# A change to a kernel

A Trainium2 kernel in raw Bass. Each change is traced through the code before it is run; then its result is given, and at the end why.

## The inputs

From the reference program:

~~~python
D_MODEL = 1024
BATCH = 1
SEQ = 512
DEPTH = 2
DEC_BATCH = 1
DEC_SEQ = 32
PAST_LEN = 1024
CHUNK = 64
N_EVEN = (DEPTH + 1) // 2
N_ODD = DEPTH // 2
D_A = D_MODEL // 2
D_B = D_MODEL // 2
CONV_A_WIDTH = 31
POOL_WINDOWS = (2, 4, 8, 16)
N_POOL_GROUPS = len(POOL_WINDOWS)
D_POOL_GROUP = D_B // N_POOL_GROUPS
POOL_BUF = max(POOL_WINDOWS) - 1
D_IN_EVEN = 2 * D_A + D_B
D_C = D_MODEL
CONV_C_WIDTH = 3
PEER_HEADS = 8
PEER_NKEYS = 128
PEER_EXPERTS = PEER_NKEYS * PEER_NKEYS
PEER_TOPK = 16
PEER_DQ = 256
PEER_DHALF = PEER_DQ // 2
PEER_BLOCK = 128
N_MOD = 6
EPS = 1e-6
kernel_name = 'hybrid_conv_pool_peer_stream_step'
~~~

The reference program's inputs, by name, type and shape:

~~~text
x_prompt: float32 [1, 512, 1024]
x_sample: float32 [1, 32, 1024]
state_conv_a: float32 [1, 1, 30, 512]
state_pool_b: float32 [1, 1, 15, 512]
state_conv_c: float32 [1, 1, 2, 1024]
c_prompt: float32 [1, 1024]
c_sample: float32 [1, 1024]
norm_mix_g: float32 [2, 1024]
norm_ffn_g: float32 [2, 1024]
w_ada: float32 [2, 1024, 6144]
b_ada: float32 [2, 6144]
w_in_even: float32 [1, 1024, 1536]
dw_a: float32 [1, 31, 512]
db_a: float32 [1, 512]
ln_a_g: float32 [1, 512]
ln_a_b: float32 [1, 512]
w_pool: float32 [1, 4, 128, 128]
pool_scale: float32 [1, 512]
w_out_even: float32 [1, 1024, 1024]
w_in_odd: float32 [1, 1024, 3072]
dw_c: float32 [1, 3, 1024]
w_out_odd: float32 [1, 1024, 1024]
peer_wq: float32 [2, 1024, 2048]
peer_k1: float32 [2, 8, 128, 128]
peer_k2: float32 [2, 8, 128, 128]
peer_u: float32 [2, 16384, 1024]
peer_v: float32 [2, 16384, 1024]
final_g: float32 [1024]
~~~

## The kernel

This version passes the check below. Parts that the changes do not touch are left out, as marked.

~~~python
from contextlib import ExitStack, contextmanager
import numpy as np
import concourse.bass as bass
from concourse import mybir
ALU = mybir.AluOpType
ACT = mybir.ActivationFunctionType
AX = mybir.AxisListType
F32 = mybir.dt.float32
F16 = mybir.dt.float16
U32 = mybir.dt.uint32
P = 128
D = 1024
KD = D // P
LAYERS = 2
NP_, NS_ = 512, 32
T = NP_ + NS_
# ... lines 17 to 19 left out
KA = DA // P
# ... lines 21 to 23 left out
HEADS, NKEYS, TOPK = 8, 128, 16
# ... lines 25 to 29 left out
PAIRS = 4
U_SCALE, W_SCALE = 32.0, 16.0
GROUPS = NKEYS // 4
BODIES = GROUPS // 2
AHEAD = GROUPS
SUB = 8
# ... lines 36 to 47 stand in the diff
EARLY = 4
FIRST_SLOTS = (0, 2, 1, 3)
# ... lines 50 to 57 left out
ODD_ORDER = (2, 3, 4, 5, 0, 1)
EA_PAD, EB_PAD, EC_PAD = WA - 1, PB, WC - 1
EA_W, EB_W, EC_W = T + 2 * EA_PAD, T + 2 * EB_PAD, T + 2 * EC_PAD
# ... lines 61 to 71 left out
    def at(self, ahead=0):
# ... lines 73 to 92 left out
class Walk:
# ... lines 94 to 97 left out
        (self.act if reader == "act" else self.dve).n += n
        return self.use.n - 1
# ... lines 100 to 111 stand in the diff
    for tile in ROUTE:
        for i in range(SPAN[tile]):
            for j in range(4):
                block[m, j] = n
# ... lines 116 to 133 left out
TURN_NO = {_t: ROUTE.index(_t) + 1 for _t in ROUTE}
# ... lines 135 to 147 left out
def place(u):
    return PAIR_OF[u]
# ... lines 150 to 166 left out
FIRST_USES = POOL_AT + KA + 1
def _schedule():
    use = act = 0
    pairs = [u % (PAIRS - 1) for u in range(FIRST_USES)]
# ... lines 171 to 197 left out
def build(nc, xT, vectors, state_a, state_b, state_c, w_pool, keys, whole_w, split_w, U, V,
          out_y, out_ap, out_as, out_bp, out_bs, out_cp, out_cs, gates_dram, act_dram, x_dram):
    with ExitStack() as ctx:
        def sb(name, shape, dt=F32):
            return ctx.enter_context(nc.sbuf_tensor(name, shape, dt))
        def sem(name):
            return ctx.enter_context(nc.semaphore(name))
        X = sb("X", [P, KD, T])
        H = sb("H", [P, KD, T])
        ACCF = sb("ACC", [P, KD * T])
        ACC = ACCF[:, :].rearrange("p (k t) -> p k t", k=KD)
# ... lines 209 to 214 left out
        ident = sb("ident", [P, P])
        iota = sb("iota", [P, TOPK])
        pairs = sb("pairs", [P, P, 2], F16)
        mod = sb("mod", [P, LAYERS, 6 * KD, 2])
        scale = sb("scale", [P, LAYERS, 2, KD, 2])
        stat = sb("stat", [P, 3, T])
# ... lines 221 to 227 stand in the diff
            v = arena[:, at:at + n]
            if dt is not F32:
                v = v.bitcast(dt)
            names = "abcd"[:len(shape)]
            if len(shape) > 1:
                sizes = {k: s for k, s in zip(names, shape)}
                v = v.rearrange(f"p ({' '.join(names)}) -> p {' '.join(names)}", **sizes)
            return v
# ... lines 236 to 244 left out
        EA = part(0, KA, EA_W)
        EB = part(2416, KA, EB_W)
        CONV = part(4712, KA, EB_W)
# ... lines 248 to 250 left out
        PT = part(12448, 2, KA, EB_W)
        ada_at = [part(7008, SLOT), part(12448, SLOT), ring[:, 1, :], ring[:, 3, :],
                  H[:, :, :].rearrange("p k t -> p (k t)")[:, 0:SLOT], ring[:, 1, :], ring[:, 0, :]]
        taps = [home[:, i * P:(i + 1) * P] for home, n in (
            (part(17040, 8 * P), 8), (early[:, 1464:1464 + 4 * P], 4), (part(11104, 2 * P), 2), (taps_home, 2)) for i in range(n)]
        BG = part(0, KD, T)
# ... lines 257 to 268 stand in the diff
        ZT = part(8704 + QBUF * T, 4, NKEYS)
        QS = part(8704 + QBUF * T + 4 * NKEYS, NQ, NS_)
        V16 = arena[:, 14848:15872].rearrange("p (t h j k) -> p t h j k", t=4, h=HEADS, j=2)
        V5 = part(15872, 2, 2, TOPK)
# ... lines 273 to 289 left out
        GG = small[:, 400:528].rearrange("p (h k) -> p h k", h=HEADS)
        P8 = small[:, 528:656].bitcast(U32).rearrange("p (h k) -> p h k", h=HEADS)
        KEYS = small[:, 656:912].rearrange("p (j n) -> p j n", j=2)
        stage = ACCF[:, 0:4096].rearrange("p (s g t e) -> p s g t e", s=2, g=BODIES, t=BATCH)
        HM = [a.bitcast(F16).rearrange("p (s k t) -> p s k t", s=2, k=KD) for a in (ACCF[:, :], part(8768, KD * T))]
        X16 = X[:, :, :].rearrange("p k t -> p (k t)").bitcast(F16).rearrange("p (k n) -> p k n", k=KD)
        def h16(k, h, s):
# ... lines 297 to 305 stand in the diff
        vec_in, x_in, state_in, pool_in, keys_in = (sem(x) for x in "vec_in x_in state_in pool_in keys_in".split())
        mm_done = sem("mm_done")
        act_read = sem("act_read")
        dve_read = sem("dve_read")
        consts_made, pads_made, c_in = sem("consts_made"), sem("pads_made"), sem("c_in")
        ada_in = [sem(f"ada_in{i}") for i in range(7)]
        early_high, early_split = sem("early_high"), sem("early_split")
        rows_done, rows_read, turn_done, turn_read = (sem(x) for x in "rows_done rows_read turn_done turn_read".split())
        pooled, z_made, z_high = sem("pooled"), sem("z_made"), sem("z_high")
        c_sigmoid, cact_ready, mod_ready = sem("c_sigmoid"), sem("cact_ready"), sem("mod_ready")
        sq_ready, std_ready, xn_ready, h_ready = (sem(x) for x in "sq_ready std_ready xn_ready h_ready".split())
        glu_ready, conv_ready, centered, ln_sig, z_ready = (
            sem(x) for x in "glu_ready conv_ready centered ln_sig z_ready".split())
        shifted, exped, gates_ready = sem("shifted"), sem("exped"), sem("gates_ready")
        hot_ready, keys_found = sem("hot_ready"), sem("keys_found")
        g_written = [sem(f"g_written{i}") for i in range(2)]
        raw_in = [sem(f"raw_in{i}") for i in range(2)]
        high_made = [sem(f"high_made{i}") for i in range(2)]
        split = [sem(f"split{i}") for i in range(2)]
        act_stored = [sem(f"act_stored{i}") for i in range(2)]
        act_in = [sem(f"act_in{i}") for i in range(2)]
        x_stored, x_back = sem("x_stored"), sem("x_back")
        hm_high, hm_split = sem("hm_high"), sem("hm_split")
        h_high, h_split, wf_ready, w_high = sem("h_high"), sem("h_split"), sem("wf_ready"), sem("w_high")
# ... lines 330 to 336 stand in the diff
        g_in, w_ready = sem("g_in"), sem("w_ready")
        dve_step, pool_step, y_ready, y_out, state_out = (sem(x) for x in "dve_step pool_step y_ready y_out state_out".split())
        SEG = ((0, NP_, 0), (NP_, T, 1))
        mod_at = {"sh1": 0, "sc1": 1, "g1": 2, "sh2": 3, "sc2": 4, "g2": 5}
        CONSTS = 5
        MID = NP_ // 2
        COLS = (slice(0, MID), slice(MID, T))
        HALF_SEG = (((0, MID, 0),), ((MID, NP_, 0), (NP_, T, 1)))
        PASSES = ((0, 0), (0, 1), (1, 0))
        def ps(u, n=T):
            return PS[:, place(u), 0:n]
        def ps_row(u):
            return PS[:, place(u), AT_PS:AT_PS + T]
# ... lines 350 to 356 stand in the diff
            def load_ada(s):
                i, before = ada_buffer(s)
                if before is not None:
                    sp.wait_ge(rows_done, before + 1)
                sp.dma_start(ada_at[i], whole_w[s]).then_inc(ada_in[i], 16)
            def load_raw(lane, src, n):
                if n is not None:
                    sp.wait_ge(split[lane], n)
                sp.dma_start(raw[lane], src).then_inc(raw_in[lane], 16)
            def group_of(source, l, group):
                return source[l, group] if isinstance(group, int) else \
                    source[l, bass.ds(group, 1)].rearrange("o p n -> (o p) n")
# ... lines 369 to 375 stand in the diff
                        if n == 2:
                            load_raw(0, split_w[0], None)
                        load_ada(s)
                    sp.wait_ge(rows_done, FIRST_SLOTS.index(1) + 1)
# ... lines 380 to 383 left out
                    sp.wait_ge(hm_split, KD)
                    load_ada(EARLY + 2)
                    sp.wait_ge(split[1], 1)
# ... lines 387 to 401 left out
                else:
                    for i in range(IN_SLOTS[1] + 4):
                        if i < IN_SLOTS[1]:
                            src = split_w[7 + ODD_ORDER[i]]
                        elif i < IN_SLOTS[1] + 2:
                            src = whole_w[2 * ADA_SLOTS + 2 + i - IN_SLOTS[1]]
                        else:
                            src = split_w[7 + i - 2]
                        load_raw(i % 2, src, BEFORE[0][i % 2] + GROUPS + i // 2)
                    q_slot = 7 + IN_SLOTS[1] + 2
                sp.dma_start(keyT[:, :, :], keys[l]).then_inc(keys_in, 16)
                for h in range(2):
                    sp.wait_ge(dve_read, RESIDUAL[l][h])
                    sp.dma_start(x_dram.rearrange("p (k t) -> p k t", k=KD)[:, :, COLS[h]], X[:, :, COLS[h]]).then_inc(x_stored, 16)
                for lane in range(2):
# ... lines 417 to 422 stand in the diff
                    load_raw(lane, ahead_of, BEFORE[l][lane] + m // 2 + 1)
                def store_act(m):
                    sp.wait_ge(act_read, U_ACT[l] + BLOCK_AT[m, 3] + 1)
                    sp.dma_start(act_dram[:, m, :], ahead[:, m % 2, :, :].rearrange("p j t -> p (j t)")).then_inc(
                        act_stored[m % 2], 16)
# ... lines 428 to 434 stand in the diff
                    for i in range(SPAN[tile]):
                        u_turn(m)
# ... lines 437 to 442 left out
                for m in range(GROUPS - 2, GROUPS):
                    u_turn(m)
                    if m == GROUPS - 2:
                        for s in range(2):
                            sp.wait_ge(g_written[s], 16 * (l + 1) * NBATCH // 2)
# ... lines 448 to 457 stand in the diff
                sp.wait_ge(mm_done, U_USE[l] + U_USES)
                sp.dma_start(X[:, :, :].rearrange("p k t -> p (k t)"), x_dram).then_inc(x_back, 16)
                def next_g(body):
# ... lines 461 to 479 stand in the diff
                v_turn(BODIES - 2)
            for h in range(2):
                for i in range(4):
                    sp.wait_ge(y_ready, KD * h + 2 * i + 2)
                    sp.dma_start(out_y[:, 2 * i:2 * i + 2, COLS[h]], H[:, 2 * i:2 * i + 2, COLS[h]]).then_inc(y_out, 16)
            sp.wait_ge(y_out, 16 * 8)
            sp.wait_ge(state_out, 16 * 6)
        @block.tensor
        def _(pe):
# ... lines 489 to 503 left out
            def project(u, i, h, ks, start, stop, ready=None):
                for k in ks:
                    if ready is not None:
                        ready(k)
                    for c in range(2):
                        at = k * 512 + (2 * i + c) % 4 * P
                        for n, (pw, ph) in enumerate(PASSES):
                            mm = pe.matmul(ps_pair(u, h)[:, c, :], parts[i // 2][:, pw, at:at + P], Z16[:, ph, k, COLS[h]],
# ... lines 512 to 602 left out
            def queries(l):
# ... lines 604 to 607 left out
                for c in range(4, NQ):
# ... lines 609 to 612 left out
                    for k in range(KD):
                        for n, (pw, ph) in enumerate(PASSES):
                            for half in range(2):
                                mm = pe.matmul(ps_row(u)[:, COLS[half]], parts[lane][:, pw, k * 512 + c % 4 * P:k * 512 + (c % 4 + 1) * P],
# ... lines 617 to 622 left out
            def scores(l, c):
                u = begin("act")
                pe.wait_ge(act_read, Q_ACT[l] + QUERY_AT[c] + 1)
                for t in range(4):
                    mm = pe.matmul(PS[:, place(u), t * P:(t + 1) * P], QT[:, c % QBUF, t * P:(t + 1) * P], keyT[:, c, :],
                                   start=True, stop=True)
                mm.then_inc(mm_done, 1)
            def sample_scores(l):
                u = begin("act")
                pe.wait_ge(act_read, Q_ACT[l] + QUERY_AT[NQ - 1] + 1)
                for x in range(4):
                    for g in range(4):
                        c, at = 4 * g + x, g * NS_
# ... lines 636 to 647 stand in the diff
                for k in range(KD):
                    for n, (pu, ph) in enumerate(PASSES):
                        for half in range(2):
# ... lines 651 to 663 stand in the diff
                    b, e = 4 * half + i // 2, i % 2
                    for n in range(2):
                        mm = pe.matmul(ps(u, 1024)[:, i * P:(i + 1) * P], E2[:, buf, b, :, e], G1[:, buf, n, b, :, e],
                                       start=(n == 0), stop=(n == 1))
                mm.then_inc(mm_done, 1)
            def expert_chunk(lane, grp, c, halves, first=False, last=False):
                i = c // 2
                for j in range(4):
                    if c == 0 and 0 in halves:
                        pe.wait_ge(w_ready, wts.at(j + 1))
# ... lines 674 to 680 stand in the diff
            def v_group(lane, first=False):
                pe.wait_ge(split[lane], lanes[lane].at(1))
                for c in range(KD):
                    mm = expert_chunk(lane, lane, c, range(2), first)
                mm.then_inc(v_done, 1)
                wts.n += 4
                lanes[lane].n += 1
            def last_v_group(l):
                split_ready(1)
                def pair(i, h):
                    u = w.take("dve")
                    for c in range(2):
                        mm = expert_chunk(1, 1, 2 * i + c, (h,), last=True)
                    mm.then_inc(mm_done, 1)
                    last[place(u)] = ("dve", w.dve.at())
                for i in range(4):
# ... lines 697 to 703 stand in the diff
                    half_sums(2 * l + 1, 1, begin("dve"))
                wts.n += 4
            for l in range(LAYERS):
                if l == 0:
# ... lines 708 to 712 left out
                    column_sums(begin("dve"), H, range(KD), KD, sq_ready, 1).then_inc(mm_done, 1)
# ... lines 714 to 759 left out
                    for n, k in enumerate((0, 1, 3, 2)):
# ... lines 761 to 764 left out
                        for a, b, s in SEG:
                            mm = pe.matmul(ps(u_sum)[:, a:b], ones[:, :], CONV[:, k, a + s * EA_PAD:b + s * EA_PAD],
# ... lines 767 to 781 left out
                else:
# ... lines 783 to 788 left out
                    for i in range(4):
                        if i % 2 == 0:
                            split_ready(i // 2)
                        project(begin("dve"), i, 0, range(KD), True, True,
                                lambda k: pe.wait_ge(z_ready, KA + k + 1)).then_inc(mm_done, 1)
# ... lines 794 to 796 left out
                for tile in ROUTE:
                    for i in range(SPAN[tile]):
                        lane = m % 2
                        pe.wait_ge(split[lane], lanes[lane].at(1))
# ... lines 801 to 807 stand in the diff
                                gate_step((FIRST_BATCH[tile] + s // 2) % 2, s % 2)
                        lanes[lane].n += 1
                        m += 1
                for m in range(GROUPS - 2, GROUPS):
                    lane = m % 2
                    pe.wait_ge(split[lane], lanes[lane].at(1))
# ... lines 814 to 823 left out
        def _(act):
            w, lanes, cast = Walk(), (Count(), Count()), Count()
            def next_use():
                act.wait_ge(mm_done, w.use.at(1))
                return w.take("act")
# ... lines 829 to 899 left out
            for l in range(LAYERS):
# ... lines 901 to 1052 left out
                act.copy(S5, PS[:, place(u), 0:512].rearrange("p (x n) -> p x n", x=4)).then_inc(act_read, 1)
                def gelu(dst):
                    u = next_use()
                    act.activation(dst, ps_row(u), ACT.Gelu_apprx_tanh,
                                   scale=1.0 / U_SCALE).then_inc(act_read, 1)
                def room(m):
# ... lines 1059 to 1065 stand in the diff
                    act.activation(GT, ps(u)[:, 2 * P:3 * P], ACT.Copy, scale=W_SCALE).then_inc(act_read, 1)
                def take_gates(n, half):
# ... lines 1068 to 1071 left out
                    act.copy(stage[:, n % 2, :, SUB * half:SUB * (half + 1), :],
                             ps(u, 1024).rearrange("p (t g e) -> p g t e", t=SUB, e=8)).then_inc(act_read, 1)
                m = 0
                for tile in ROUTE:
                    for i in range(SPAN[tile]):
                        room(m)
# ... lines 1078 to 1084 stand in the diff
                            for s in gate_steps(tile, i, j):
                                take_gates(FIRST_BATCH[tile] + s // 2, s % 2)
# ... lines 1087 to 1129 left out
        def _(pool):
            steps = 0
            def link(ins):
                nonlocal steps
                steps += 1
                ins.then_inc(pool_step, 1)
                pool.wait_ge(pool_step, steps)
# ... lines 1137 to 1151 left out
            for l in range(LAYERS):
                if l:
                    pool.wait_ge(w_ready, NKEYS + 2)
                    pool.memset(EC[:, :, 0:EC_PAD], 0.0).then_inc(pads_made, 1)
                    pool.dma_start(EC[:, :, EC_PAD + NP_:2 * EC_PAD + NP_], state_c).then_inc(c_in, 16)
# ... lines 1157 to 1176 stand in the diff
            carried = [0]
            def next_use():
                dve.wait_ge(mm_done, w.use.at(1))
                return w.take("dve")
            def link(ins):
                ins.then_inc(dve_step, 1)
                step.n += 1
                settle(dve_step, step.at())
# ... lines 1185 to 1196 left out
            def half_inverse_root(norm, h, meanwhile=None):
                t, u = COLS[h], next_use()
                dve.tensor_scalar(stat[:, 0, t], ps_pair(u, h)[:, 0, :], 1.0 / D, EPS, ALU.mult, ALU.add).then_inc(dve_read, 1)
                if meanwhile is not None:
                    meanwhile()
                dve.wait_ge(half_root, 2 * norm + h + 1)
                link(dve.tensor_tensor(stat[:, 1, t], stat[:, 0, t], stat[:, 2, t], ALU.mult))
                link(dve.tensor_tensor(stat[:, 1, t], stat[:, 1, t], stat[:, 2, t], ALU.mult))
                link(dve.tensor_scalar(stat[:, 1, t], stat[:, 1, t], -0.5, 1.5, ALU.mult, ALU.add))
                link(dve.tensor_tensor(stat[:, 2, t], stat[:, 1, t], stat[:, 2, t], ALU.mult))
            def half_norm(norm, h, dst, meanwhile=None):
                half_inverse_root(norm, h, meanwhile)
                t, made = COLS[h], (2 * norm + h) * KD
                for k in range(KD):
                    dve.tensor_tensor(H[:, k, t], X[:, k, t], stat[:, 2, t], ALU.mult).then_inc(half_xn, 1)
                if norm % 2 == 0:
                    dve.wait_ge(x_stored, 16 * (norm + h + 1))
                for k in range(KD):
                    dve.wait_ge(half_mod, made + k + 1)
                    dve.tensor_copy(dst(0, k), H[:, k, t]).then_inc(h_high, 1)
                    dve.wait_ge(h_high, made + k + 1)
                    dve.tensor_tensor(dst(1, k), H[:, k, t], dst(0, k), ALU.subtract).then_inc(h_split, 1)
# ... lines 1219 to 1263 left out
            for l in range(LAYERS):
# ... lines 1265 to 1501 left out
                    if c % 4 == 3:
                        low(c // 4 % 2, U_SCALE)
# ... lines 1504 to 1512 stand in the diff
                def candidates(best, n):
                    link(dve.tensor_tensor(CAND[:, 0:n, :].rearrange("p h (a b) -> p h a b", a=TOPK),
                                           best[:, :, 0, :].unsqueeze(3).to_broadcast(shape(n)),
                                           best[:, :, 1, :].unsqueeze(2).to_broadcast(shape(n)), ALU.add))
# ... lines 1517 to 1544 left out
                def normalize(tile, n):
                    dve.wait_ge(exped, l * len(ROUTE) + TURN_NO[tile])
                    link(dve.tensor_reduce(ZS[:, 0:n], GG[:, 0:n, :], AX.X, ALU.add))
                    link(dve.reciprocal(RZ[:, 0:n], ZS[:, 0:n]))
# ... lines 1549 to 1557 stand in the diff
                    link(dve.tensor_copy(ROW_I, by_1))
                    link(dve.tensor_scalar(ROW_I, ROW_I, 2, None, ALU.logical_shift_right))
                    link(dve.tensor_copy(PART_A, ROW_I))
                    link(dve.scalar_tensor_tensor(out=PART_A, in0=PART_A, scalar=508.0, in1=by_1, op0=ALU.mult, op1=ALU.add))
                    link(dve.scalar_tensor_tensor(out=PART_A, in0=by_2, scalar=4.0, in1=PART_A, op0=ALU.mult, op1=ALU.add))
# ... lines 1563 to 1584 stand in the diff
                    one.then_inc(dve_step, 1)
                    step.n += 1
# ... lines 1587 to 1591 left out
                for tile in ROUTE:
# ... lines 1593 to 1595 left out
                    for i in range(SPAN[tile]):
# ... lines 1597 to 1600 left out
                            link(pick(0, n))
                        if i == (0 if tile == SAMPLE else 2):
# ... lines 1603 to 1623 stand in the diff
                        m += 1
# ... lines 1625 to 1631 stand in the diff
                def weights_low(group):
                    grp = group % 2
                    for j in range(4):
                        wf.n += 1
                        dve.wait_ge(w_high, wf.at())
                        dve.tensor_tensor(WT[:, grp, 1, j, :], AB[:, grp, j, :], WT[:, grp, 0, j, :], ALU.subtract).then_inc(
                            w_ready, 1)
                def final(ks, h):
                    for k in ks:
                        dve.scalar_tensor_tensor(out=H[:, k, COLS[h]], in0=X[:, k, COLS[h]], scalar=vecs("final_g")[:, k:k + 1],
# ... lines 1642 to 1682 stand in the diff
                    expert_pair(i, 0)
                if not last:
                    low(0, U_SCALE)
                for i in range(2, 4):
                    expert_pair(i, 0)
# ... lines 1688 to 1696 stand in the diff
                    final(range(2), 0)
                expert_pair(3, 1)
                if last:
                    final(range(2, KD), 0)
                dve.wait_ge(dve_read, w.dve.at())
            half_inverse_root(3, 1)
            final(range(KD), 1)
def kernel(**inputs):
# ... lines 1705 to 1731 left out
    split = [slots(w) for w in (x["w_in_even"][0], x["peer_wq"][0], x["w_in_odd"][0], x["peer_wq"][1])]
# ... lines 1733 to 1762 left out
~~~

## The check

Each version is built for the chip and then run in the instruction-level simulator with its race detector on. The run must end, and the outputs must be finite and agree with the reference within bounds. A version can fail by a data race, a semaphore race, a deadlock, NaN or inf, wrong values, a read of memory that it has not written, or a refusal by the build. The simulator fills memory that was never written with NaN and refuses most reads of bytes that still belong to an earlier tile.

## Change 1, to the kernel above

~~~diff
--- before.py
+++ after.py
@@ -36,12 +36,17 @@
 BATCH = 2 * SUB
 QBUF = 4
 SAMPLE = 4
-ROUTE = (SAMPLE, 0, 1, 2, 3)
-SPAN = {SAMPLE: 2, 0: 7, 1: 7, 2: 7, 3: 7}
-PICKS = NS_ * HEADS * TOPK // P
-V_HOMES = 4
-SUMS_FROM, SUMS_BY = 8, 2
-TILE_BATCHES = {t: 0 if t == SAMPLE else P // BATCH for t in ROUTE}
+OWN_TILE = 3
+ROUTE = (SAMPLE, OWN_TILE, 0, 1, 2)
+SPAN = {SAMPLE: 4, OWN_TILE: 5, 0: 7, 1: 7, 2: 7}
+OWN = 128
+OWN_AT = OWN_TILE * P
+OWN_SEG = slice(OWN_AT, OWN_AT + OWN)
+DENSE = T - OWN
+PICKS = HEADS * TOPK
+BLOCK = 4
+V_HOMES = 8
+TILE_BATCHES = {t: (NS_ if t == SAMPLE else P - OWN if t == OWN_TILE else P) // BATCH for t in ROUTE}
 NBATCH = sum(TILE_BATCHES.values())
 ADA_SLOTS, IN_SLOTS, OUT_SLOTS, Q_SLOTS = 12, (3, 6), 2, 4
 BEFORE = ((5, 4), (5 + GROUPS + 6, 4 + GROUPS + 6))
@@ -100,12 +105,18 @@
     def steps(self, act=0, dve=0):
         return (self.use, act + dve), (self.act, act), (self.dve, dve)
 def turn_group(tile):
-    return None if tile == SAMPLE else SPAN[tile] - 3
+    if TILE_BATCHES[tile] == 0:
+        return None
+    return SPAN[tile] - (3 if TILE_BATCHES[tile] == P // BATCH else 2)
 def gate_steps(tile, i, j):
-    if tile == SAMPLE:
-        return range(0)
+    if TILE_BATCHES[tile] < P // BATCH:
+        return range(j, j + 1) if TILE_BATCHES[tile] and i == SPAN[tile] - 1 else range(0)
     first = i - (SPAN[tile] - 2)
     return range(8 * first + 2 * j, 8 * first + 2 * j + 2) if first >= 0 else range(0)
+def dense_at(tile, b):
+    if tile == SAMPLE:
+        return NP_ - OWN + b * BATCH
+    return tile * P + b * BATCH
 def _u_phase():
     n = m = 0
     block, gate, turned = {}, {}, {}
@@ -221,7 +232,7 @@
         carrier = sb("carrier", [P, 4])
         arena = sb("arena", [P, 18176])
         taps_home = sb("taps", [P, 2 * P])
-        spare_home = sb("fold", [P, NS_])
+        spare_home = sb("which", [P, 1])
         def part(at, *shape, dt=F32):
             n = int(np.prod(shape))
             assert at + n <= 18176, at + n
@@ -257,12 +268,11 @@
         EC = part(4352, KD, EC_W)
         YO = part(13120, KD, EC_W)
         YS = early[:, 0:D]
-        v_home = [ACCF[:, i * D:(i + 1) * D] for i in range(V_HOMES)]
-        own = taps_home[:, :].rearrange("p (a n) -> p a n", a=8)
-        OWN_ACT, OWN_GATE, OWN_W, PART_A, PART_B = (own[:, i, :] for i in range(5))
-        ACT_I, ROW_I = own[:, 5, :].bitcast(U32), own[:, 6, :].bitcast(U32)
-        WHICH = own[:, 7, 0:1]
-        FOLD = spare_home[:, :]
+        v_home = [home[:, i * D:(i + 1) * D] for home in (ACCF, H[:, :, :].rearrange("p k t -> p (k t)"))
+                  for i in range(V_HOMES // 2)]
+        OWN_GATE, OWN_ACT, OWN_W = part(17408, PICKS), part(17536, PICKS), part(17664, PICKS)
+        ACT_I, ROW_I = part(17792, PICKS, dt=U32), part(17920, PICKS, dt=U32)
+        WHICH = spare_home[:, 0:1]
         S = part(0, 4, NQ, NKEYS)
         S5 = part(8192, 4, NKEYS)
         QT = part(8704, QBUF, T)
@@ -297,9 +307,10 @@
             at = NP_ * h + WIDTHS[h] * s
             return X16[:, k, at:at + WIDTHS[h]]
         ahead = H[:, :, :].rearrange("p (a j) t -> p a j t", a=2)
-        AB = part(0, 2, 4, NP_)
-        GB = arena[:, 4096:4096 + 2 * NP_ * 8]
-        WT = part(12288, 2 * 4 * NP_).bitcast(F16).rearrange("p (g s j t) -> p g s j t", g=2, s=2, j=4)
+        AB = part(0, 2, 4, DENSE)
+        GB = arena[:, 4096:4096 + 2 * DENSE * 8]
+        WT = part(12288, 2 * 4 * DENSE).bitcast(F16).rearrange("p (g s j t) -> p g s j t", g=2, s=2, j=4)
+        PART_A = part(6656, PICKS)
         raw = [ring[:, i, :] for i in range(2)]
         parts = [ring[:, 2 + i, :].bitcast(F16).rearrange("p (s n) -> p s n", s=2) for i in range(2)]
         PS = ctx.enter_context(nc.psum_tensor("PS", [P, PAIRS, 1024], F32))
@@ -330,7 +341,8 @@
         half_sq, half_root, half_xn, half_mod = (sem(x) for x in "half_sq half_root half_xn half_mod".split())
         squares_added = sem("squares_added")
         v_done = sem("v_done")
-        rows_found, own_in, sums_done, fold_made = (sem(x) for x in "rows_found own_in sums_done fold_made".split())
+        rows_found, sums_done = (sem(x) for x in "rows_found sums_done".split())
+        own_in = [sem(f"own_in{i}") for i in range(4)]
         v_in = [sem(f"v_in{i}") for i in range(V_HOMES)]
         spare = sb("spare", [P, 1])
         taps_made = sem("taps_made")
@@ -350,7 +362,8 @@
         def ps_pair(u, h):
             return PS[:, place(u), :].rearrange("p (b c) -> p b c", b=2)[:, :, 0:WIDTHS[h]]
         def ps_expert(i, h):
-            return PS[:, 2 * h + i // 2, 512 * (i % 2):512 * (i % 2) + 512].rearrange("p (b c) -> p b c", b=2)
+            n = (MID, DENSE - MID)[h]
+            return PS[:, 2 * h + i // 2, 512 * (i % 2):512 * (i % 2) + 2 * n].rearrange("p (b c) -> p b c", b=2)
         block = ctx.enter_context(nc.Block())
         @block.sync
         def _(sp):
@@ -369,7 +382,7 @@
             sp.dma_start(vec[:, :], vectors).then_inc(vec_in, 16)
             sp.dma_start(X[:, :, :], xT).then_inc(x_in, 16)
             view = gates_dram.rearrange("p g t e -> g p (t e)")
-            of_prompt = act_dram.rearrange("p m (j t) -> p m j t", j=4)
+            of_token = act_dram.rearrange("p m (j t) -> p m j t", j=4)
             for l in range(LAYERS):
                 if l == 0:
                     for n, s in enumerate(FIRST_SLOTS):
@@ -417,6 +430,11 @@
                     load_raw(lane, split_w[q_slot + lane], BEFORE[l][lane] - 1)
                 for lane in range(2):
                     load_raw(lane, U[l, lane], BEFORE[l][lane])
+                def load_act(lane, src):
+                    for at, to in ((0, OWN_AT), (OWN_SEG.stop, T)):
+                        n = to - at
+                        dst = 0 if at == 0 else OWN_AT
+                        sp.dma_start(AB[:, lane, :, dst:dst + n], src[:, :, at:to]).then_inc(act_in[lane], 16)
                 def u_turn(m):
                     lane = m % 2
                     ahead_of = U[l, m + 2] if m + 2 < GROUPS else V[l, m + 2 - GROUPS]
@@ -428,7 +446,7 @@
                 def spill(tile, b):
                     n = FIRST_BATCH[tile] + b
                     sp.wait_ge(act_read, U_ACT[l] + GATE_AT[tile, 2 * b + 1] + 1)
-                    sp.dma_start(gates_dram[:, :, tile * P + b * BATCH:tile * P + (b + 1) * BATCH, :],
+                    sp.dma_start(gates_dram[:, :, dense_at(tile, b):dense_at(tile, b) + BATCH, :],
                                  stage[:, n % 2, :, :, :]).then_inc(g_written[n % 2], 16)
                 m = 0
                 for tile in ROUTE:
@@ -448,10 +466,10 @@
                         for k in range(2):
                             if k:
                                 sp.wait_ge(g_in, 16 * (l * BODIES + k))
-                            sp.dma_start(GB[:, k * NP_ * 8:(k + 1) * NP_ * 8], view[k][:, 0:NP_ * 8]).then_inc(g_in, 16)
+                            sp.dma_start(GB[:, k * DENSE * 8:(k + 1) * DENSE * 8], view[k][:, 0:DENSE * 8]).then_inc(g_in, 16)
                         for k in range(2):
                             sp.wait_ge(act_stored[k], 16 * (l * BODIES + 1))
-                            sp.dma_start(AB[:, k, :, :], of_prompt[:, k, :, 0:NP_]).then_inc(act_in[k], 16)
+                            load_act(k, of_token[:, k, :, :])
                     store_act(m)
                 for lane in range(2):
                     sp.wait_ge(act_stored[lane], 16 * (l + 1) * BODIES)
@@ -461,19 +479,18 @@
                     sp.wait_ge(w_ready, body * 8 + (l * NKEYS + 10))
                     sp.wait_ge(g_in, body * 16 + 16 * (l * BODIES + 2))
                     if isinstance(body, int):
-                        dst, src = GB[:, (body % 2) * NP_ * 8:(body % 2 + 1) * NP_ * 8], view[body + 2][:, 0:NP_ * 8]
+                        dst, src = GB[:, (body % 2) * DENSE * 8:(body % 2 + 1) * DENSE * 8], view[body + 2][:, 0:DENSE * 8]
                     else:
-                        dst = GB[:, bass.ds((body % 2) * (NP_ * 8), NP_ * 8)]
-                        src = view[bass.ds(body + 2, 1)].rearrange("o p n -> (o p) n")[:, 0:NP_ * 8]
+                        dst = GB[:, bass.ds((body % 2) * (DENSE * 8), DENSE * 8)]
+                        src = view[bass.ds(body + 2, 1)].rearrange("o p n -> (o p) n")[:, 0:DENSE * 8]
                     sp.dma_start(dst, src).then_inc(g_in, 16)
                 def v_turn(body):
                     for lane in range(2):
                         group = body * 2 + (2 + lane)
                         load_raw(lane, group_of(V, l, group), body + (BEFORE[l][lane] + BODIES + 1))
                         sp.wait_ge(w_ready, body * 8 + (l * NKEYS + 4 * lane + 4 + 2))
-                        src = of_prompt[:, group, :, 0:NP_] if isinstance(group, int) else \
-                            of_prompt[:, bass.ds(group, 1), :, :].rearrange("p o j t -> p (o j) t")[:, :, 0:NP_]
-                        sp.dma_start(AB[:, lane, :, :], src).then_inc(act_in[lane], 16)
+                        load_act(lane, of_token[:, group, :, :] if isinstance(group, int) else
+                                 of_token[:, bass.ds(group, 1), :, :].rearrange("p o j t -> p (o j) t"))
                 with sp.Fori(0, BODIES - 2) as body:
                     v_turn(body)
                     next_g(body)
@@ -636,12 +653,12 @@
                         mm = pe.matmul(PS[at:at + NS_, place(u), x * NKEYS:(x + 1) * NKEYS], QS[:, c, :], keyT[:, c, :],
                                        start=True, stop=True)
                 mm.then_inc(mm_done, 1)
-            def fold_samples(l):
+            def own_to_columns(l):
                 u = begin("dve")
-                pe.wait_ge(fold_made, 1)
                 pe.wait_ge(sums_done, PICKS * (l + 1))
                 for k in range(KD):
-                    mm = pe.matmul(ps(u)[:, k * NS_:(k + 1) * NS_], YS[:, k * P:(k + 1) * P], FOLD, start=True, stop=True)
+                    mm = pe.matmul(ps(u, D)[:, k * P:k * P + OWN], YS[0:OWN, k * P:(k + 1) * P], ident[0:OWN, 0:OWN],
+                                   start=True, stop=True)
                 mm.then_inc(mm_done, 1)
             def u_block(lane, j):
                 u = begin("act")
@@ -651,13 +668,23 @@
                             mm = pe.matmul(ps_row(u)[:, COLS[half]], parts[lane][:, pu, k * 512 + j * P:k * 512 + (j + 1) * P],
                                            h16(k, half, ph), start=(k == n == 0), stop=(k == KD - 1 and n == 2))
                 mm.then_inc(mm_done, 1)
-            def turn_picks(n):
+            def turn_picks(n, sample):
                 u = begin("act")
                 pe.wait_ge(keys_found, n)
                 pe.wait_ge(gates_ready, n)
-                for j in range(2):
-                    pe.transpose(ps(u)[:, j * P:(j + 1) * P], KEYS[:, j, :], ident[:, :])
-                pe.transpose(ps(u)[:, 2 * P:3 * P], GG.rearrange("p h k -> p (h k)"), ident[:, :]).then_inc(mm_done, 1)
+                if sample:
+                    for g in range(4):
+                        at = g * NS_
+                        for j in range(2):
+                            pe.matmul(PS[at:at + NS_, place(u), j * P:j * P + NS_], KEYS[:, j, 0:NS_], ident[:, at:at + NS_],
+                                      start=True, stop=True)
+                        mm = pe.matmul(PS[at:at + NS_, place(u), 2 * P:2 * P + NS_], GG[:, 0:2, :].rearrange("p h k -> p (h k)"),
+                                       ident[:, at:at + NS_], start=True, stop=True)
+                else:
+                    for j in range(2):
+                        pe.transpose(ps(u)[:, j * P:(j + 1) * P], KEYS[:, j, :], ident[:, :])
+                    mm = pe.transpose(ps(u)[:, 2 * P:3 * P], GG.rearrange("p h k -> p (h k)"), ident[:, :])
+                mm.then_inc(mm_done, 1)
             def gate_step(buf, half):
                 u = begin("act")
                 for i in range(SUB):
@@ -674,7 +701,7 @@
                     for n, (pv, pw) in enumerate(PASSES):
                         for h in halves:
                             mm = pe.matmul(ps_expert(i, h)[:, c % 2, :], parts[lane][:, pv, j * D + c * P:j * D + (c + 1) * P],
-                                           WT[:, grp, pw, j, h * MID:(h + 1) * MID],
+                                           WT[:, grp, pw, j, (0, MID)[h]:(MID, DENSE)[h]],
                                            start=(first and c % 2 == 0 and j == n == 0), stop=(last and j == 3 and n == 2),
                                            skip_group_check=True)
                 return mm
@@ -697,7 +724,7 @@
                     pair(i, 0)
                 pair(0, 1)
                 half_sums(2 * l + 1, 0, begin("dve"))
-                fold_samples(l)
+                own_to_columns(l)
                 for i in range(1, 4):
                     pair(i, 1)
                 if l + 1 == LAYERS:
@@ -801,7 +828,7 @@
                         for j in range(4):
                             u_block(lane, j)
                             if j == 0 and i == turn_group(tile):
-                                turn_picks(l * len(ROUTE) + TURN_NO[tile])
+                                turn_picks(l * len(ROUTE) + TURN_NO[tile], tile == SAMPLE)
                             for s in gate_steps(tile, i, j):
                                 if s % 2 == 0:
                                     pe.wait_ge(hot_ready, l * NBATCH + FIRST_BATCH[tile] + s // 2 + 1)
@@ -1059,7 +1086,7 @@
                     stored = l * BODIES + m // 2
                     if stored:
                         act.wait_ge(act_stored[m % 2], 16 * stored)
-                def take_picks(n):
+                def take_picks():
                     u = next_use()
                     act.copy(IT, ps(u, 2 * P).rearrange("p (j t) -> p j t", j=2))
                     act.activation(GS[:, 0, :], ps(u)[:, 2 * P:3 * P], ACT.Copy, scale=W_SCALE)
@@ -1078,7 +1105,7 @@
                         for j in range(4):
                             gelu(ahead[:, m % 2, j, :])
                             if j == 0 and i == turn_group(tile):
-                                take_picks(tile)
+                                take_picks()
                             if (i, j) == ((1, 0) if tile == SAMPLE else (2, 1)):
                                 act.wait_ge(shifted, l * len(ROUTE) + TURN_NO[tile])
                                 act.activation(GG, GG, ACT.Exp).then_inc(exped, 1)
@@ -1157,20 +1184,28 @@
                 pool.wait_ge(rows_found, l + 1)
                 for s in range(2):
                     pool.wait_ge(g_written[s], 16 * (l + 1) * NBATCH // 2)
-                def gather_rows(i):
+                def gather_row(i):
+                    home = i % V_HOMES
                     if i >= V_HOMES:
                         pool.wait_ge(sums_done, PICKS * l + i - V_HOMES + 1)
-                    pool.indirect_dma_start(v_home[i % V_HOMES], None, V.rearrange("l g p (j n) -> (l g p j) n", j=4),
-                                            bass.IndirectOffsetOnAxis(ap=ROW_I[:, i:i + 1], axis=0)).then_inc(v_in[i % V_HOMES], 16)
-                for i in range(V_HOMES):
-                    gather_rows(i)
+                    pool.indirect_dma_start(v_home[home][0:OWN, :], None, V.rearrange("l g p (j n) -> (l g p j) n", j=4),
+                                            bass.IndirectOffsetOnAxis(ap=ROW_I[0:OWN, i:i + 1], axis=0)).then_inc(v_in[home], 16)
+                def gather_act(i):
+                    pool.indirect_dma_start(OWN_ACT[0:OWN, i:i + 1], None, act_dram.rearrange("p m (n o) -> (p m n) o", o=1),
+                                            bass.IndirectOffsetOnAxis(ap=ACT_I[0:OWN, i:i + 1], axis=0)).then_inc(own_in[i // BLOCK % 4], 16)
+                for i in range(V_HOMES // 2):
+                    gather_row(i)
                 for lane in range(2):
                     pool.wait_ge(act_stored[lane], 16 * (l + 1) * BODIES)
-                for i in range(PICKS):
-                    pool.indirect_dma_start(OWN_ACT[:, i:i + 1], None, act_dram.rearrange("p m (n o) -> (p m n) o", o=1),
-                                            bass.IndirectOffsetOnAxis(ap=ACT_I[:, i:i + 1], axis=0)).then_inc(own_in, 16)
-                for i in range(V_HOMES, PICKS):
-                    gather_rows(i)
+                for i in range(2 * BLOCK):
+                    gather_act(i)
+                for i in range(V_HOMES // 2, V_HOMES):
+                    gather_row(i)
+                for n in range(2, PICKS // BLOCK):
+                    for i in range(BLOCK * n, BLOCK * (n + 1)):
+                        gather_act(i)
+                    for i in range(BLOCK * n, BLOCK * (n + 1)):
+                        gather_row(i)
         @block.vector
         def _(dve):
             w, step, lanes, wf = Walk(), Count(), (Count(), Count()), Count()
@@ -1504,9 +1539,9 @@
                 dve.wait_ge(act_read, q_done + 2 * NQ + 1)
                 link(find(lambda x: V5[:, x // 2, x % 2, :], lambda x: I5[:, x // 2, x % 2, :], lambda x: S5[:, x, :], 4))
                 if l == 0:
-                    link(dve.tensor_reduce(FOLD, ident[:, :].rearrange("p (g t) -> p t g", g=4), AX.X, ALU.add))
-                    link(dve.tensor_tensor(PART_A, FOLD, pairs[:, 0:NS_, 0], ALU.mult))
-                    dve.tensor_reduce(WHICH, PART_A, AX.X, ALU.add).then_inc(fold_made, 1)
+                    link(dve.tensor_tensor(taps_home[:, 0:P], ident[:, :], pairs[:, :, 0], ALU.mult))
+                    link(dve.tensor_reduce(WHICH, taps_home[:, 0:P], AX.X, ALU.add))
+                    link(dve.tensor_scalar(WHICH, WHICH, float(OWN_AT), None, ALU.add))
                 u_base = w.use.n
                 def shape(n):
                     return [P, n, TOPK, TOPK]
@@ -1549,9 +1584,8 @@
                     dve.tensor_tensor(GG[:, 0:n, :], GG[:, 0:n, :], RZ[:, 0:n].unsqueeze(2).to_broadcast([P, n, TOPK]),
                                       ALU.mult).then_inc(gates_ready, 1)
                 def rows_of_picks():
-                    by_1, by_2 = KEYS[:, 0, 0:PICKS], KEYS[:, 1, 0:PICKS]
+                    by_1, by_2 = KEYS[:, 0, :], KEYS[:, 1, :]
                     link(dve.tensor_scalar(PART_A, by_1, float(T), WHICH, ALU.mult, ALU.add))
-                    link(dve.tensor_scalar(PART_A, PART_A, float(NP_), None, ALU.add))
                     link(dve.scalar_tensor_tensor(out=PART_A, in0=by_2, scalar=float(AHEAD * 4 * T), in1=PART_A,
                                                   op0=ALU.mult, op1=ALU.add))
                     link(dve.tensor_copy(ACT_I, PART_A))
@@ -1563,22 +1597,31 @@
                     link(dve.tensor_scalar(PART_A, PART_A, float(l * NKEYS * NKEYS), None, ALU.add))
                     dve.tensor_copy(ROW_I, PART_A).then_inc(rows_found, 1)
                 def own_sum(i):
-                    home, by = v_home[i % V_HOMES], OWN_W[:, i:i + 1]
-                    dve.wait_ge(v_in[i % V_HOMES], 16 * (l * (PICKS // V_HOMES) + i // V_HOMES + 1))
+                    home = i % V_HOMES
+                    rows, by = v_home[home][0:OWN, :], OWN_W[0:OWN, i:i + 1]
+                    dve.wait_ge(v_in[home], 16 * (l * (PICKS // V_HOMES) + i // V_HOMES + 1))
                     if i:
                         dve.wait_ge(sums_done, PICKS * l + i)
-                        ins = dve.scalar_tensor_tensor(out=YS, in0=home, scalar=by, in1=YS, op0=ALU.mult, op1=ALU.add)
+                        ins = dve.scalar_tensor_tensor(out=YS[0:OWN, :], in0=rows, scalar=by, in1=YS[0:OWN, :],
+                                                       op0=ALU.mult, op1=ALU.add)
                     else:
-                        ins = dve.tensor_scalar(YS, home, by, None, ALU.mult)
+                        ins = dve.tensor_scalar(YS[0:OWN, :], rows, by, None, ALU.mult)
                     ins.then_inc(sums_done, 1)
+                def own_block(n):
+                    at = slice(BLOCK * n, BLOCK * (n + 1))
+                    dve.wait_ge(own_in[n % 4], 16 * BLOCK * (l * (PICKS // BLOCK // 4) + n // 4 + 1))
+                    link(dve.tensor_tensor(OWN_W[0:OWN, at], OWN_ACT[0:OWN, at], OWN_GATE[0:OWN, at], ALU.mult))
+                    for i in range(BLOCK * n, BLOCK * (n + 1)):
+                        own_sum(i)
                 def hot(tile, b):
                     n = FIRST_BATCH[tile] + b
                     if n >= 2:
                         before = [(t, n - 2 - FIRST_BATCH[t]) for t in ROUTE if 0 <= n - 2 - FIRST_BATCH[t] < TILE_BATCHES[t]][0]
                         dve.wait_ge(mm_done, u_base + GATE_AT[before[0], 2 * before[1] + 1] + 1)
                     buf = n % 2
+                    at = b * BATCH + (OWN if tile == OWN_TILE else 0)
                     def of(values):
-                        return values[:, b * BATCH:(b + 1) * BATCH].rearrange("p (b e) -> p b e", e=2).unsqueeze(2).to_broadcast(
+                        return values[:, at:at + BATCH].rearrange("p (b e) -> p b e", e=2).unsqueeze(2).to_broadcast(
                             [P, SUB, P, 2])
                     row = pairs[:, :, :].unsqueeze(1).to_broadcast([P, SUB, P, 2])
                     one = dve.tensor_tensor(G1[:, buf, 1, :, :, :], row, of(IT[:, 0, :]), ALU.is_equal)
@@ -1603,21 +1646,20 @@
                             pick(1, n).then_inc(keys_found, 1)
                         if i == (1 if tile == SAMPLE else 2):
                             normalize(tile, n)
-                        if tile == SAMPLE and i == 0:
-                            dve.wait_ge(keys_found, l * len(ROUTE) + 1)
+                        if tile == OWN_TILE and i == 2:
+                            dve.wait_ge(keys_found, l * len(ROUTE) + TURN_NO[tile])
                             rows_of_picks()
-                        if tile == SAMPLE and i == 1:
-                            dve.wait_ge(gates_ready, l * len(ROUTE) + 1)
-                            link(dve.tensor_scalar(OWN_GATE, GG[:, 0:2, :].rearrange("p h k -> p (h k)"), W_SCALE, None, ALU.mult))
+                            dve.wait_ge(gates_ready, l * len(ROUTE) + TURN_NO[tile])
+                            link(dve.tensor_scalar(OWN_GATE, GG[:, :, :].rearrange("p h k -> p (h k)"), W_SCALE, None, ALU.mult))
                         if i == turn_group(tile):
                             dve.wait_ge(act_read, q_done + 2 * NQ + 1 + TURN_AT[tile] + 1)
                             link(dve.tensor_tensor(GS[:, 1, :], GT, GS[:, 0, :], ALU.subtract))
                             hot(tile, 0)
                             hot(tile, 1)
-                        if tile != SAMPLE and i == turn_group(tile) + 1:
+                        if TILE_BATCHES[tile] == 8 and i == turn_group(tile) + 1:
                             for b in range(2, 6):
                                 hot(tile, b)
-                        if tile != SAMPLE and i == turn_group(tile) + 2:
+                        if TILE_BATCHES[tile] == 8 and i == turn_group(tile) + 2:
                             for b in range(6, 8):
                                 hot(tile, b)
                         low(m % 2, U_SCALE)
@@ -1625,7 +1667,7 @@
                 w.take("act", U_USES)
                 def weigh(group):
                     grp = group % 2
-                    gates = GB[:, (group // 2 % 2) * NP_ * 8:(group // 2 % 2 + 1) * NP_ * 8].rearrange("p (t e) -> p t e", e=8)
+                    gates = GB[:, (group // 2 % 2) * DENSE * 8:(group // 2 % 2 + 1) * DENSE * 8].rearrange("p (t e) -> p t e", e=8)
                     for j in range(4):
                         a = AB[:, grp, j, :]
                         dve.tensor_tensor(a, a, gates[:, :, 4 * grp + j], ALU.mult).then_inc(wf_ready, 1)
@@ -1642,41 +1684,44 @@
                                                  in1=stat[:, 2, COLS[h]], op0=ALU.mult, op1=ALU.mult).then_inc(y_ready, 1)
                 def expert_pair(i, h):
                     next_use()
+                    pieces = ((0, MID, 0),) if h == 0 else ((MID, OWN_AT, 0),) + (
+                        ((OWN_SEG.stop, NP_, 0),) if OWN_SEG.stop < NP_ else ()) + ((NP_, T, 1),)
                     for c in range(2):
-                        k, t = 2 * i + c, slice(h * MID, (h + 1) * MID)
-                        ins = dve.scalar_tensor_tensor(out=X[:, k, t], in0=ps_expert(i, h)[:, c, :],
+                        k = 2 * i + c
+                        for a, b, s in pieces:
+                            at = a - h * MID - (OWN if a >= OWN_SEG.stop else 0)
+                            ins = dve.scalar_tensor_tensor(out=X[:, k, a:b], in0=ps_expert(i, h)[:, c, at:at + b - a],
+                                                           scalar=mod[:, l, mod_at["g2"] * KD + k, s:s + 1],
+                                                           in1=X[:, k, a:b], op0=ALU.mult, op1=ALU.add)
+                    ins.then_inc(dve_read, 1)
+                def own_back():
+                    v = ps(next_use(), D).rearrange("p (k t) -> p k t", k=KD)
+                    for k in range(KD):
+                        ins = dve.scalar_tensor_tensor(out=X[:, k, OWN_SEG], in0=v[:, k, 0:OWN],
                                                        scalar=mod[:, l, mod_at["g2"] * KD + k, 0:1],
-                                                       in1=X[:, k, t], op0=ALU.mult, op1=ALU.add)
+                                                       in1=X[:, k, OWN_SEG], op0=ALU.mult, op1=ALU.add)
                     ins.then_inc(dve_read, 1)
-                def samples_back():
-                    v = ps(next_use(), KD * NS_).rearrange("p (k t) -> p k t", k=KD)
-                    at = mod_at["g2"] * KD
-                    own_y = YS[:, 0:KD * NS_].rearrange("p (k t) -> p k t", k=KD)
-                    link(dve.tensor_tensor(own_y, v, mod[:, l, at:at + KD, 1:2].to_broadcast([P, KD, NS_]), ALU.mult))
-                    dve.tensor_tensor(X[:, :, NP_:T], X[:, :, NP_:T], own_y, ALU.add).then_inc(dve_read, 1)
                 def final(ks, h):
                     for k in ks:
                         dve.scalar_tensor_tensor(out=H[:, k, COLS[h]], in0=X[:, k, COLS[h]], scalar=vecs("final_g")[:, k:k + 1],
                                                  in1=stat[:, 2, COLS[h]], op0=ALU.mult, op1=ALU.mult).then_inc(y_ready, 1)
-                dve.wait_ge(act_in[0], 16 * (l * BODIES + 1))
+                dve.wait_ge(act_in[0], 32 * (l * BODIES + 1))
                 dve.wait_ge(g_in, 16 * (l * BODIES + 1))
                 weigh(0)
                 low(0, 1.0)
                 weights_low(0)
+                block = 0
                 for g in range(1, GROUPS):
-                    dve.wait_ge(act_in[g % 2], 16 * (l * BODIES + g // 2 + 1))
+                    dve.wait_ge(act_in[g % 2], 32 * (l * BODIES + g // 2 + 1))
                     dve.wait_ge(g_in, 16 * (l * BODIES + g // 2 + 1))
                     if g > 1:
                         dve.wait_ge(v_done, (GROUPS - 1) * l + g - 1)
                     weigh(g)
                     low(g % 2, 1.0)
                     weights_low(g)
-                    if g == SUMS_FROM:
-                        dve.wait_ge(own_in, 16 * PICKS * (l + 1))
-                        link(dve.tensor_tensor(OWN_W, OWN_ACT, OWN_GATE, ALU.mult))
-                    if SUMS_FROM <= g < SUMS_FROM + PICKS // SUMS_BY:
-                        for d in range(SUMS_BY):
-                            own_sum(SUMS_BY * (g - SUMS_FROM) + d)
+                    while block < (g - 1) * PICKS // (BLOCK * (GROUPS - 2)):
+                        own_block(block)
+                        block += 1
                 last = l + 1 == LAYERS
                 dve.wait_ge(x_back, 16 * (l + 1))
                 for i in range(2):
@@ -1688,9 +1733,9 @@
                 expert_pair(0, 1)
                 dve.wait_ge(dve_read, w.dve.at() - 1)
                 if last:
-                    half_inverse_root(3, 0, samples_back)
+                    half_inverse_root(3, 0, own_back)
                 else:
-                    half_norm(1, 0, lambda s, k: HM[1][:, s, k, COLS[0]], samples_back)
+                    half_norm(1, 0, lambda s, k: HM[1][:, s, k, COLS[0]], own_back)
                 for i in range(1, 3):
                     expert_pair(i, 1)
                 if last:
~~~

### Trace

1. The diff in order.
- Constants: OWN_TILE=3, ROUTE, SPAN, OWN=128, DENSE=416, PICKS=128, BLOCK=4, V_HOMES=8, TILE_BATCHES.
- `turn_group`, `gate_steps` and `dense_at`: when and where gates go.
- Tables: WHICH gets its own [P,1]. Four homes lie in ACCF and four in H. The OWN tables sit at arena 17408 and up, and AB/GB/WT/PART_A are resized.
- Semaphores: four `own_in`; `fold_made` goes.
- `ps_expert` is narrowed, `load_act` issues two DMAs, and spills go through `dense_at`.
- PE: `own_to_columns`, a sample form of `turn_picks`, and narrower WT columns.
- Pool: gathers by block. DVE: WHICH, row indices, `own_block`, `hot`, `expert_pair`, `own_back`, and waits of 32.

2. Route counts. SPAN adds to 4+5+7+7+7=30=GROUPS-2. Batches are 2, 0, 8, 8, 8, so NBATCH=26, with 13 of each parity. The wait `16 * (l + 1) * NBATCH // 2` gives 208 and 416, equal to 13 DMAs of 16 per layer. Since 26 is even, buffer parity carries into layer 1.

3. Sample gates. `turn_group(SAMPLE)`=2. At i=3 `range(j, j+1)` yields steps 0..3, which are two batches in two halves. DVE makes hot(0) and hot(1) at i=2. Tile 0 turns at i=4 and steps at i=5,6, 16 steps. Its batch 0 is n=2 and looks back to sample batch 0, whose step 1 exists. The SP lines that call `spill` are left out.

4. Does the sample turn put picks in the right place? `sample_scores` puts heads 2g, 2g+1 of token t at partition 32g+t. The matmul gives out[m,t]=KEYS[32g+t,j,m] at partitions 32g+m. That is 128 picks per token in columns 0..31, and `hot` reads `at`=0 and 16 only. ACT still copies columns 32..127 of each block. Those hold old PSUM data: U blocks cover the row from AT_PS, and scores write columns 0:512. They are old but not obviously unwritten, and nothing reads the copies. The pair map itself is left out. Keys and gates are waited for by `keys_found` and `gates_ready`.

5. Own indices. WHICH = sum of ident*pairs[:, :, 0] + 384 = 384+p. The act index is by_1*544 + by_2*69632 + WHICH, at most about 8.9 million, below 2^24 and so exact. It matches `(p m n)`, with by_1=4m+j. The row index is 508*(by_1>>2)+by_1+4*by_2 = 512g+j+4p, which fits `(l g p j)`. These run on DVE with a `link` between steps.

6. Does PART_A at 6656..6784 clobber live scores? S tile 3 spans 6144..8192. PART_A is written at OWN_TILE i=2, after that tile's picks were found. Tiles 0..2 lie below 6144. GB (4096..10752) covers it too, but loads near m=30 after `g_written`, whose gates follow later DVE `hot` work. No overlap in time appears.

7. Other arena spans: AB ends at 3328, WT is 12288..15616, and the own tables are 17408..18048, under 18176. Of the own tables, YO, which ends at 13120+4384=17504, meets only OWN_GATE, a mixer buffer against a V-phase table. Taps at 17040..18064 belong to the even mixer. HM[1] ends at 13120, and the last group reads WT half 1 from 13952, so `half_norm` does not hit it. The declarations in lines 273 to 289 are left out.

8. Homes. ACCF homes wait for `g_written`, so `stage` has been read. H homes 4..7 are filled only after `act_stored` on both lanes reaches its total, so `ahead` has been read. H is next written in ACT's `square_pair`, which waits for `dve_read` from `expert_pair`. The block loop at g=31 reaches 30*128/120=32 blocks, so all sums precede it, and `own_back` also waits on a matmul that waited for `sums_done`.

9. Can one `own_in` wait be met by another block's increments? Block n uses n%4, with target 64*(8l+n//4+1). Pool issues the acts of block n after rows of block n-1, whose last wait is sums_done >= 4n-8, meaning blocks through n-3 are summed. Block n-4, the previous user of that semaphore, is therefore consumed. The Trainium skill's DMA page warns about two in-flight DMAs sharing a semaphore. Here the four DMAs of one block share it, but the wait takes their full 64, so it is sound.

10. `v_in` gets 16 gathers per home per layer, target 16*(16l+i//8+1). A home is refilled only after sums_done >= i-7, which covers its last reader. Deadlock? Acts of block n need only sums of block n-3, and DVE's block n needs acts and rows of block n: rows 4n..4n+3 need sums through 4n-5. No cycle.

11. `load_act` copies 0:384 to 0:384 and 512:544 to 384:416, both +16, and DVE waits multiples of 32. The next load waits on `w_ready`, after AB has been used. Spills place samples at 384..415, which agrees, and GB takes 416*8.

12. PSUM. `ps_expert(i, 1)` holds 2*160=320 columns in one bank, and the first start clears that bank while column c=1 finds clear bits, as the skill's PSUM page describes. `expert_pair(.,1)`: 256:384 from column 0, then 512:544 from 512-256-128=128, with s=1. `own_back` adds 384:512 with s=0. Every column is updated once.

13. `own_to_columns` now fills both banks of its pair. `begin` works by pair, as `last[place(u)]` records, so the second bank has the same protection. Its eight starts are separate products into disjoint columns. It gives out[d,token]=YS[token,d], which `own_back` reads as k by token. ACT's wait before squaring half 1 is left out; sample columns already needed the same point in the sequence.

14. YS is chained by `sums_done`, and OWN_W is settled by `link` before use. Layer 1 rewrites of ACT_I and ROW_I come after all layer 0 gathers were waited for.

15. No fault follows from the printed lines. The riskiest access is the gather into H, closed by the `act_stored` wait ahead of homes 4..7. What remains uncertain is in lines left out: arena neighbours, spill calls and the pair schedule. The forecast is a pass.

Verdict before the run: it passes the check (chance of passing: 75 in 100).

### Result

The version passed the check. It also gave the right result on a Trainium2 chip.

## Why change 1 passed

A near version failed with a semaphore race:

~~~text
SemaphoreRace: DVE (I-27151) waits for semaphore $171 own_in >= 64, which can be met by Pool (I-23772) (incremented it to 16), Pool (I-23775) (incremented it to 32), Pool (I-23778) (incremented it to 48), Pool (I-23781) (incremented it to 64) and also by Pool (I-23808) (incremented it to 144), Pool (I-23811) (incremented it to 160), Pool (I-23814) (incremented it to 176), Pool (I-23817) (incremented it to 192): on hardware the wait may pass after either.
~~~

From that version to this one:

~~~diff
--- before.py
+++ after.py
@@ -342,5 +342,6 @@
         squares_added = sem("squares_added")
         v_done = sem("v_done")
-        rows_found, own_in, sums_done = (sem(x) for x in "rows_found own_in sums_done".split())
+        rows_found, sums_done = (sem(x) for x in "rows_found sums_done".split())
+        own_in = [sem(f"own_in{i}") for i in range(4)]
         v_in = [sem(f"v_in{i}") for i in range(V_HOMES)]
         spare = sb("spare", [P, 1])
@@ -1192,5 +1193,5 @@
                 def gather_act(i):
                     pool.indirect_dma_start(OWN_ACT[0:OWN, i:i + 1], None, act_dram.rearrange("p m (n o) -> (p m n) o", o=1),
-                                            bass.IndirectOffsetOnAxis(ap=ACT_I[0:OWN, i:i + 1], axis=0)).then_inc(own_in, 16)
+                                            bass.IndirectOffsetOnAxis(ap=ACT_I[0:OWN, i:i + 1], axis=0)).then_inc(own_in[i // BLOCK % 4], 16)
                 for i in range(V_HOMES // 2):
                     gather_row(i)
@@ -1609,5 +1610,5 @@
                 def own_block(n):
                     at = slice(BLOCK * n, BLOCK * (n + 1))
-                    dve.wait_ge(own_in, 16 * (PICKS * l + BLOCK * (n + 1)))
+                    dve.wait_ge(own_in[n % 4], 16 * BLOCK * (l * (PICKS // BLOCK // 4) + n // 4 + 1))
                     link(dve.tensor_tensor(OWN_W[0:OWN, at], OWN_ACT[0:OWN, at], OWN_GATE[0:OWN, at], ALU.mult))
                     for i in range(BLOCK * n, BLOCK * (n + 1)):
~~~

The easiest place to break is the act gathers. Pool issues blocks 0 and 1, then rows 4 to 7, then block 2, with no `sums_done` wait among them, so DVE's wait for block 0 runs while later gathers are in flight.

The near version counts all of them on one `own_in`. Its message names the wait `own_in >= 64`, the increments to 16..64 (block 0) and those to 144..192, the 9th to 12th gathers, which are block 2. A DMA's increment that a wait on DMA increments did not count is safe when it is ordered after the wait or after the increments that the wait counted; it races when it is ordered after neither. The Trainium skill's DMA page warns that a wait on a semaphore shared by DMAs in flight can pass too early.

Here `own_in[i // BLOCK % 4]` puts block 2 on another semaphore. Block 0 next shares with block 4. Before block 4's acts, Pool issues row 15, whose `pool.wait_ge(sums_done, PICKS * l + i - V_HOMES + 1)` is 8 in layer 0. Eight sums mean blocks 0 and 1 are summed, so block 0's wait has passed. For any n from 4 on, the last such wait is 4n-8, covering blocks through n-3, while the semaphore's previous user is n-4. The four gathers of one block share a semaphore, but the wait takes all 64.

The trace in hindsight. The forecast was right. Step 9 decided it, and its numbers recount: row 4n-1 waits for 4n-8 sums, and the target is 64*(8l+n//4+1). Step 15 ranked the gather into H as riskiest, though the near failure was at step 9's place.

Step 4 is false in "nothing reads the copies": `dve.tensor_tensor(GS[:, 1, :], GT, GS[:, 0, :], ALU.subtract)` reads all 128 columns, the stale 32..127 included. `hot` takes only columns 0..31 for samples.

The result settles for this run the doubts on those old PSUM columns, the pair map, arena neighbours and ACT's wait before squaring. Steps 3, 4, 7 and 13 touched left-out lines.

To carry over. When indirect DMAs are issued ahead in blocks and counted on rotating semaphores, compute the last consumer wait that the issuing queue passes before a semaphore is reused, and check that it covers the wait, or at least the counted increments, of that semaphore's previous block.
